# A change to a kernel

A Trainium2 kernel in Tile. Each change is traced through the code before it is run; then its result is given, and at the end why.

## The inputs

From the reference program:

~~~python
D_MODEL = 1024
BATCH = 1
SEQ = 2048
DEPTH = 1
D_MIX = D_MODEL
S5_WIDTH = D_MIX // 4
S5_GROUP = 16
S5_GROUPS = S5_WIDTH // S5_GROUP
S5_STATE = 64
S5_MIN_DECAY = 1e-4
GLA_WIDTH = D_MIX // 2
GLA_HEADS = 4
GLA_DV = GLA_WIDTH // GLA_HEADS
GLA_DK = GLA_DV // 2
GLA_KEY_WIDTH = GLA_HEADS * GLA_DK
GLA_GATE_RANK = 16
GLA_TAU = 16.0
GLA_CHUNK = 64
LRU_WIDTH = D_MIX - S5_WIDTH - GLA_WIDTH
LRU_BLOCKS = 8
LRU_BLOCK = LRU_WIDTH // LRU_BLOCKS
LRU_CONV = 4
LRU_C = 8.0
D_FF = 4 * D_MODEL
DEEPNORM_ALPHA = (2 * DEPTH) ** 0.25
DEEPNORM_BETA = (8 * DEPTH) ** -0.25
LN_EPS = 1e-5
RMS_EPS = 1e-6
SPLIT_SIZES = (S5_WIDTH, GLA_KEY_WIDTH, GLA_KEY_WIDTH, GLA_WIDTH, GLA_WIDTH,
               GLA_GATE_RANK, LRU_WIDTH, LRU_WIDTH)
D_IN = sum(SPLIT_SIZES)
kernel_name = 'hymba_style_s5_gla_rglru_deepnorm'
_first_inputs = setup_inputs
_narrow_inputs = setup_inputs
~~~

## The kernel

This version passes the check below. Parts that the changes do not touch are left out, as marked.

~~~python
import math
from contextlib import ExitStack
import concourse.bass as bass
import concourse.tile as tile
from concourse import mybir
from concourse.masks import make_identity
from concourse._compat import with_exitstack
F32 = mybir.dt.float32
F32R = mybir.dt.float32r
I32 = mybir.dt.int32
AF = mybir.ActivationFunctionType
ALU = mybir.AluOpType
P = 128
SEQ = 2048
D = 1024
KD = D // P
DFF = 4096
ALPHA = 2.0 ** 0.25
LN_EPS = 1e-5
RMS_EPS = 1e-6
TAU_INV = 1.0 / 16.0
BLK = 512
NBLK = SEQ // BLK
C_U, C_Q, C_K, C_V, C_R, C_GZ, C_LX, C_LG = 0, 256, 512, 768, 1280, 1792, 1808, 2064
NCH = SEQ // 8
# ... lines 26 to 33 left out
):
    nc = tc.nc
    V, S, G, T = nc.vector, nc.scalar, nc.gpsimd, nc.tensor
    PSUM = bass.MemoryType.PSUM
    xf = x[0]
    of = out[0]
    w_in_v = w_in[0].rearrange("(k p) c -> p k c", p=P)
    w1_v = mlp_w1[0].rearrange("(k p) f -> p k f", p=P)
    def load(dst, src):
        nc.sync.dma_start(dst, src)
    def store(dst, src):
        nc.sync.dma_start(dst, src)
    def gload(dst, src):
        nc.gpsimd.dma_start(dst, src)
    gstore = gload
    const = ctx.enter_context(tc.tile_pool(name="const", bufs=1))
    dram = ctx.enter_context(tc.tile_pool(name="dram", bufs=1, space=bass.MemoryType.DRAM))
    actp = ctx.enter_context(tc.tile_pool(name="actp", bufs=1))
    wp = ctx.enter_context(tc.tile_pool(name="wp", bufs=4))
    rowp = ctx.enter_context(tc.tile_pool(name="rowp", bufs=2))
    wst = ctx.enter_context(tc.tile_pool(name="wst", bufs=2))
    gbp = ctx.enter_context(tc.tile_pool(name="gbp", bufs=2))
    smallp = ctx.enter_context(tc.tile_pool(name="smallp", bufs=4))
    psp = ctx.enter_context(tc.tile_pool(name="psp", bufs=1, space=PSUM))
    PS_BUFS = {"mm": 3, "tp": 1, "gla": 2, "s5": 1, "lru": 1}
    def psum(tag, shape, nm):
        return psp.tile(shape, F32, tag=tag, name=nm, bufs=PS_BUFS[tag])
    ring = ["mm", "gla", "mm", "s5", "mm", "gla", "lru"]
    ring_at = [0]
    def psum_any(shape, nm):
        ring_at[0] = (ring_at[0] + 1) % len(ring)
        return psum(ring[ring_at[0]], shape, nm)
    h_d = dram.tile([SEQ, D], F32, name="h_d")
    mix_d = dram.tile([KD, P, SEQ], F32, name="mix_d")
    u_d = dram.tile([SEQ, 256], F32, name="u_d")
    y_d = dram.tile([SEQ, 256], F32, name="y_d")
    s5w_d = dram.tile([P, 16, 5, P], F32, name="s5w_d")
    tab_d = dram.tile([P, 16, 2, NCH + 1], F32, name="tab_d")
    ident = const.tile([P, P], F32, name="ident")
    make_identity(nc, ident)
    cst = const.tile([P, 8], F32, name="cst")
    for i, v in enumerate((1.0, -0.5, -1.0, 0.5)):
        G.memset(cst[:, i:i + 1], v)
    one_c, mhalf_c, mone_c, half_c = (cst[:, i:i + 1] for i in range(4))
    act = actp.tile([P, 2, KD, 2, BLK], F32R, name="act")
    def f(ap):
        return ap.bitcast(F32)
    def split(pair, src):
        S.activation(pair[:, 0], src, AF.Copy)
        V.tensor_tensor(pair[:, 1], src, f(pair[:, 0]), op=ALU.subtract)
    def ln_gb(g_ap, b_ap, nm):
        g_t = gbp.tile([P, D], F32, tag="gb", name=f"g_{nm}")
        b_t = gbp.tile([P, D], F32, tag="gb", name=f"b_{nm}")
        load(g_t, g_ap.partition_broadcast(P))
        load(b_t, b_ap.partition_broadcast(P))
        return g_t, b_t
    def ln_row(r, gb, nm):
        st = smallp.tile([P, 2, 6], F32, tag="lnst", name=f"st_{nm}")
        for c in range(2):
            V.bn_stats(st[:, c, :], r[:, c * 512:(c + 1) * 512])
        mv = smallp.tile([P, 2], F32, tag="lnmv", name=f"mv_{nm}")
        V.bn_aggr(mv, st)
        rs = smallp.tile([P, 2], F32, tag="lnrs", name=f"rs_{nm}")
        V.tensor_scalar(rs[:, 0:1], mv[:, 1:2], LN_EPS, None, op0=ALU.add)
        G.tensor_tensor(rs[:, 1:2], rs[:, 0:1], mhalf_c, op=ALU.pow)
        V.scalar_tensor_tensor(r, r, mv[:, 0:1], gb[0], op0=ALU.subtract, op1=ALU.mult)
        V.scalar_tensor_tensor(r, r, rs[:, 1:2], gb[1], op0=ALU.mult, op1=ALU.add)
    def rows_to_act(r, half, t, nm):
        for kh in range(2):
            tp = psum("tp", [P, 4, P], f"tp_{nm}_{kh}")
            for j in range(4):
                k = 4 * kh + j
                T.transpose(tp[:, j, :], r[:, k * P:(k + 1) * P], ident)
            hi = act[:, half, 4 * kh:4 * kh + 4, 0, t * P:(t + 1) * P]
            lo = act[:, half, 4 * kh:4 * kh + 4, 1, t * P:(t + 1) * P]
            S.activation(hi, tp, AF.Copy)
            V.tensor_tensor(lo, tp, f(hi), op=ALU.subtract)
    def col2(ap, nm):
        t = const.tile([P, 2], F32, name=nm)
        load(t, ap.rearrange("(c p) -> p c", p=P))
        return t
    gb_in = ln_gb(ln_in_g, ln_in_b, "in")
    def fill_act(b):
        for t in range(4):
            tok = b * BLK + t * P
            r = rowp.tile([P, D], F32, tag="row", name=f"xr_{b}_{t}")
            load(r, xf[tok:tok + P, :])
            ln_row(r, gb_in, f"in{b}_{t}")
            store(h_d[tok:tok + P, :], r)
            rows_to_act(r, b % 2, t, f"h{b}_{t}")
    def unit(shape, srcs, nm):
        st = wst.tile([P] + shape, F32, tag="wst", name=f"st_{nm}")
        for ix, src in srcs:
            load(st[ix], src)
        pr = wp.tile([P, 2] + shape, F32R, tag="w", name=f"w_{nm}")
        split(pr, st)
        return pr
    ALL = slice(None)
    def unit_in(c0, w, k0=0, nk=KD, nm="w", c1=None, w1n=0):
        srcs = [((ALL, ALL, slice(0, w)), w_in_v[:, k0:k0 + nk, c0:c0 + w])]
        if w1n:
            srcs.append(((ALL, ALL, slice(w, w + w1n)), w_in_v[:, k0:k0 + nk, c1:c1 + w1n]))
        return unit([nk, w + w1n], srcs, nm)
    def lru_params():
        pr = {}
        pr["cb"] = col2(lru_conv_b[0], "lcb")
        pr["br"] = col2(lru_b_r[0], "lbr")
        pr["bi"] = col2(lru_b_i[0], "lbi")
        cw = const.tile([P, 2, 4], F32, name="lcw")
        for ct in range(2):
            for j in range(4):
                load(cw[:, ct, j:j + 1], lru_conv_w[0][j, ct * P:(ct + 1) * P].rearrange("(p o) -> p o", o=1))
        pr["cw"] = cw
        bd = const.tile([P, 2, 2, P], F32, name="lbd")
        V.memset(bd, 0.0)
        for wi, w in enumerate((lru_w_r, lru_w_i)):
            for blk in range(8):
                ct, q = divmod(blk, 4)
                load(bd[32 * q:32 * q + 32, ct, wi, 32 * q:32 * q + 32], w[0][blk])
        pr["bd"] = bd
        lam = col2(lru_lambda[0], "llam")
        e = const.tile([P, 2], F32, name="lru_e")
        w_ = const.tile([P, 8], F32, name="lru_w")
        V.tensor_scalar(w_[:, 0:2], lam, -1.0, None, op0=ALU.mult)
        V.tensor_tensor(w_[:, 2:4], lam, w_[:, 0:2], op=ALU.min)
        exp_acc(e, w_[:, 2:4], const, "lru", (P, 2))
        V.tensor_scalar(w_[:, 4:6], e, 2.0, None, op0=ALU.add)
        V.reciprocal(w_[:, 4:6], w_[:, 4:6])
        V.tensor_tensor(w_[:, 4:6], w_[:, 4:6], e, op=ALU.mult)
        z = w_[:, 4:6]
        V.tensor_tensor(w_[:, 6:8], z, z, op=ALU.mult)
        z2 = w_[:, 6:8]
        q_ = const.tile([P, 2], F32, name="lru_q")
        cf = [2.0 / (2 * i + 1) for i in range(8)]
        V.tensor_scalar(q_, z2, cf[7], None, op0=ALU.mult)
        for i in range(6, 0, -1):
            V.scalar_tensor_tensor(q_, q_, cf[i], z2, op0=ALU.add, op1=ALU.mult)
        V.scalar_tensor_tensor(q_, q_, cf[0], z, op0=ALU.add, op1=ALU.mult)
        c4 = const.tile([P, 2], F32, name="lru_c4")
        V.tensor_scalar(w_[:, 0:2], w_[:, 0:2], 0.0, None, op0=ALU.max)
        V.tensor_tensor(c4, q_, w_[:, 0:2], op=ALU.add)
        V.tensor_scalar(c4, c4, 4.0, None, op0=ALU.mult)
        pr["c4"] = c4
        c8n = const.tile([P, 2], F32, name="lru_c8n")
        V.tensor_scalar(c8n, c4, -2.0, None, op0=ALU.mult)
        pr["c8n"] = c8n
        carry = const.tile([P, 2], F32, name="lru_carry")
        V.memset(carry, 0.0)
        pr["carry"] = carry
        return pr
    MAGIC = 12582912.0
    def exp_acc(dst, src, pool, nm, shape):
        a = [pool.tile(list(shape), F32, name=f"ea{i}_{nm}") for i in range(4)]
        ni = pool.tile(list(shape), I32, name=f"eai_{nm}")
        xc, n, r, p = a
        V.tensor_scalar(xc, src, -88.0, 88.3, op0=ALU.max, op1=ALU.min)
        V.tensor_scalar(n, xc, 1.0 / math.log(2.0), MAGIC, op0=ALU.mult, op1=ALU.add)
        V.tensor_scalar(n, n, MAGIC, None, op0=ALU.subtract)
# ... lines 192 to 196 left out
        V.tensor_scalar(ni, n, 127.0, 8388608.0, op0=ALU.add, op1=ALU.mult)
        V.tensor_scalar(p, p, 1.0, None, op0=ALU.add)
        V.tensor_tensor(dst, p, ni.bitcast(F32), op=ALU.mult)
    def gla_params():
        pr = {}
        bg = const.tile([P, 2], F32, name="gbg")
        load(bg, gla_b_gate[0].rearrange("(c p) -> p c", p=P))
        pr["bg"] = bg
        ng = const.tile([P, 1], F32, name="gng")
        load(ng, gla_norm_g[0].rearrange("(p o) -> p o", o=1))
        pr["ng"] = ng
        wgu = const.tile([16, 256], F32, name="wgu")
        load(wgu, gla_w_gate_up[0])
        pr["wgu"] = wgu
        cm = const.tile([P, 4, 64], F32, name="cmask")
# ... lines 212 to 214 left out
        mk = const.tile([P, 1, 1, 64], I32, name="mk")
        mf = const.tile([P, 64], F32, name="mf")
# ... lines 217 to 222 left out
        lz = const.tile([P, 4, 2, 64], F32, name="lz")
        scb = const.tile([P, 2, 2, P], F32, name="scb")
        kz = const.tile([P, 2, 2, P], F32, name="kz")
# ... lines 226 to 231 left out
    s5["rho"] = const.tile([P, 16], F32, name="s5rho")
    s5["carry"] = const.tile([P, 16], F32, name="s5carry")
    s5["apr"] = const.tile([P, 16, 9], F32, name="s5apr")
    s5["api"] = const.tile([P, 16, 9], F32, name="s5api")
    s5["bb1"] = None
    def dup_load(dst, src_pg):
        load(dst[0:64], src_pg)
        load(dst[64:128], src_pg)
    def s5_setup1(pool):
        def t16(nm):
            return pool.tile([P, 16], F32, name=f"s5_{nm}")
        def TT(o_, a, b, op):
            V.tensor_tensor(o_, a, b, op=op)
# ... lines 245 to 250 left out
        lrdt, th, mag = t16("lrdt"), t16("th"), t16("mag")
# ... lines 252 to 257 left out
        V.tensor_scalar(n, n, MAGIC, None, op0=ALU.subtract)
# ... lines 259 to 265 left out
        V.scalar_tensor_tensor(sp, sp, 1.0, r, op0=ALU.add, op1=ALU.mult)
# ... lines 267 to 269 left out
        V.tensor_scalar(cp, cp, 1.0, None, op0=ALU.add)
        ni = pool.tile([P, 16], I32, name="s5_ni")
        b0 = pool.tile([P, 16], I32, name="s5_b0")
        b1 = pool.tile([P, 16], I32, name="s5_b1")
# ... lines 274 to 276 left out
        V.tensor_scalar(b0, ni, 1, None, op0=ALU.bitwise_and)
# ... lines 278 to 281 left out
        V.tensor_scalar(b1, ni, 2, None, op0=ALU.bitwise_and)
# ... lines 283 to 285 left out
        V.tensor_scalar(n, n, 1.0, None, op0=ALU.add)
        V.tensor_copy(ni, n)
        V.tensor_scalar(b1, ni, 2, None, op0=ALU.bitwise_and)
# ... lines 289 to 312 left out
        fr, fi, den, am1 = t16("fr"), t16("fi"), t16("den"), t16("am1")
# ... lines 314 to 317 left out
        V.tensor_scalar(am1, ar, 1.0, None, op0=ALU.subtract)
# ... lines 319 to 327 left out
        b_1 = pool.tile([P, 16, 16], F32, name="s5_b1t")
        b_2 = pool.tile([P, 16, 16], F32, name="s5_b2t")
        tb = pool.tile([P, 16, 16], F32, name="s5_tb")
# ... lines 331 to 347 left out
        for hf in range(2):
            for o_, (a, b) in ((c1p, (s5_c_re, s5_c_im)), (c2p, (s5_c_im, s5_c_re))):
                ct_ = pool.tile([P, P], F32, tag="s5_cst", name="s5_cst")
# ... lines 351 to 357 left out
        lb = pool.tile([P, 16, 2, 17], F32, name="s5_lb")
        la = pool.tile([P, 16, 2, 17], F32, name="s5_la")
        wp_ = pool.tile([P, 16, 2, 8], F32, name="s5_wp")
        wq_ = pool.tile([P, 16, 2, 8], F32, name="s5_wq")
        def square(oc, os, ic, is_):
            TT(t1, ic, ic, ALU.mult)
            TT(t2, is_, is_, ALU.mult)
            TT(z, ic, is_, ALU.mult)
            TT(oc, t1, t2, ALU.subtract)
            V.tensor_scalar(os, z, 2.0, None, op0=ALU.mult)
        for _ in range(3):
            square(cs, sn, cs, sn)
        for lst in (lb, la):
# ... lines 371 to 375 left out
            while m < 16:
                src = lst[:, :, :, 1:m + 1]
                cm = lst[:, :, 0:1, m:m + 1].to_broadcast([P, 16, 2, m])
                sm = lst[:, :, 1:2, m:m + 1].to_broadcast([P, 16, 2, m])
                TT(wp_[:, :, :, 0:m], src, cm, ALU.mult)
                TT(wq_[:, :, :, 0:m], src, sm, ALU.mult)
                TT(lst[:, :, 0, m + 1:2 * m + 1], wp_[:, :, 0, 0:m], wq_[:, :, 1, 0:m], ALU.subtract)
                TT(lst[:, :, 1, m + 1:2 * m + 1], wp_[:, :, 1, 0:m], wq_[:, :, 0, 0:m], ALU.add)
                m *= 2
            if lst is lb:
                V.tensor_copy(cs, lb[:, :, 0, 16])
                V.tensor_copy(sn, lb[:, :, 1, 16])
            yield
        for g in range(16):
            tb4 = pool.tile([P, 2, NCH + 1], F32, tag="s5_tab", name="s5_tab")
            p_ = pool.tile([P, 16, 16], F32, tag="s5_p", name="s5_p")
            q_ = pool.tile([P, 16, 16], F32, tag="s5_q", name="s5_q")
            shp = [P, 16, 16]
            bc = lb[:, g, 0, 0:16].unsqueeze(1).to_broadcast(shp)
            bs = lb[:, g, 1, 0:16].unsqueeze(1).to_broadcast(shp)
            ac = la[:, g, 0, 0:16].unsqueeze(2).to_broadcast(shp)
            as_ = la[:, g, 1, 0:16].unsqueeze(2).to_broadcast(shp)
            oc = tb4[:, 0, 0:NCH].rearrange("p (a b) -> p a b", b=16)
            os = tb4[:, 1, 0:NCH].rearrange("p (a b) -> p a b", b=16)
            G.tensor_tensor(p_, ac, bc, op=ALU.mult)
            G.tensor_tensor(q_, as_, bs, op=ALU.mult)
            G.tensor_tensor(oc, p_, q_, op=ALU.subtract)
            G.tensor_tensor(p_, ac, bs, op=ALU.mult)
            G.tensor_tensor(q_, as_, bc, op=ALU.mult)
            V.scalar_tensor_tensor(os, p_, -1.0, q_, op0=ALU.mult, op1=ALU.subtract)
            V.tensor_copy(tb4[:, 0, NCH:NCH + 1], la[:, g, 0, 16:17])
            V.tensor_scalar(tb4[:, 1, NCH:NCH + 1], la[:, g, 1, 16:17], -1.0, None, op0=ALU.mult)
            store(tab_d[:, g], tb4)
            if g % 2 == 1:
                yield
    def s5_setup2(pool):
        def TT(o_, a, b, op):
            V.tensor_tensor(o_, a, b, op=op)
        bb1, bb2, c1p, c2p = s5["bb1"], s5["bb2"], s5["c1p"], s5["c2p"]
        apr, api = s5["apr"], s5["api"]
        dsk = pool.tile([16, 16], F32, name="s5_dsk")
        load(dsk, s5_d[0].rearrange("(g c) -> c g", c=16))
        aps = pool.tile([P, 16, 9], F32, name="s5_aps")
        V.tensor_copy(aps, api)
        V.tensor_scalar(aps[0:64], aps[0:64], -1.0, None, op0=ALU.mult)
        for bt in range(8):
            gs = slice(2 * bt, 2 * bt + 2)
            w5 = pool.tile([P, 2, 5, P], F32, tag="s5_w5", name="s5_w5", bufs=2)
            xa = pool.tile([P, 2, 8, 16], F32, tag="s5_xa", name="s5_xa")
            xb = pool.tile([P, 2, 9, 16], F32, tag="s5_xb", name="s5_xb")
            o1 = pool.tile([P, 2, 9, 16], F32, tag="s5_o1", name="s5_o1")
# ... lines 427 to 436 left out
            xr = pool.tile([P, 2, 8, 16], F32, tag="s5_xr", name="s5_xr")
# ... lines 438 to 461 left out
            for j in range(2):
                g = 2 * bt + j
                T.matmul(tps[:, j, :], bb1[:, g, :], o1[:, j, 0:8].rearrange("p d c -> p (d c)"),
                         start=True, stop=True)
            tf = pool.tile([16, 2, P], F32, tag="s5_tf", name="s5_tf")
            V.tensor_copy(tf, tps)
# ... lines 468 to 472 left out
            for i in range(8):
                load(w5[16 * i:16 * i + 16, :, 2, 16 * i:P], tf[:, :, 0:P - 16 * i])
            store(s5w_d[:, gs], w5)
            yield
    gla = {}
    lru = {}
    def lru_unit(b, ct, xl, lg):
        pr = lru["p"]
        for s in range(2):
            o = 256 * s
            nm = f"{b}_{ct}_{s}"
            xc = lru["pool"].tile([P, 256], F32, tag="l_xc", name=f"xc_{nm}")
            V.tensor_scalar(xc, xl[:, o + 3:o + 259], pr["cw"][:, ct, 3:4], pr["cb"][:, ct:ct + 1],
                            op0=ALU.mult, op1=ALU.add)
            for j in range(3):
                V.scalar_tensor_tensor(xc, xl[:, o + j:o + j + 256], pr["cw"][:, ct, j:j + 1], xc,
                                       op0=ALU.mult, op1=ALU.add)
            ps = psum("lru", [P, 2, 256], f"lps_{nm}")
            for wi in range(2):
                T.matmul(ps[:, wi, :], pr["bd"][:, ct, wi, :], xc, start=True, stop=True)
            rt = lru["pool"].tile([P, 256], F32, tag="l_r", name=f"lr_{nm}")
            gi = lru["pool"].tile([P, 256], F32, tag="l_gi", name=f"lgi_{nm}")
            pt = lru["pool"].tile([P, 256], F32, tag="l_p", name=f"lp_{nm}")
            S.activation(rt, ps[:, 0, :], AF.Sigmoid, bias=pr["br"][:, ct:ct + 1])
            S.activation(gi, ps[:, 1, :], AF.Sigmoid, bias=pr["bi"][:, ct:ct + 1])
            S.activation(pt, rt, AF.Exp, scale=pr["c8n"][:, ct:ct + 1])
            S.activation(rt, rt, AF.Tanh, scale=pr["c4"][:, ct:ct + 1])
            V.tensor_tensor(xc, xc, gi, op=ALU.mult)
            S.activation(gi, rt, AF.Sqrt)
            V.scalar_tensor_tensor(rt, pt, 1.0, rt, op0=ALU.add, op1=ALU.mult)
            V.scalar_tensor_tensor(xc, pt, 1.0, xc, op0=ALU.add, op1=ALU.mult)
            V.tensor_scalar(rt, rt, -1.0, 1.0, op0=ALU.mult, op1=ALU.add)
            V.tensor_tensor(xc, xc, gi, op=ALU.mult)
            V.tensor_tensor_scan(gi, rt, xc, pr["carry"][:, ct:ct + 1], op0=ALU.mult, op1=ALU.add)
            V.tensor_copy(pr["carry"][:, ct:ct + 1], gi[:, 255:256])
            V.tensor_tensor(gi, gi, lg[:, o:o + 256], op=ALU.mult)
            tok = b * BLK + o
            gstore(mix_d[6 + ct][:, tok:tok + 256], gi)
    def gla_unit(b, hp, s, q, k, v, gzT, sr, st):
        pr = gla["p"]
        pool = gla["pool"]
        o = 256 * s
        nm = f"{b}_{hp}_{s}"
        pg = psum("gla", [P, 256], f"pg_{nm}")
        T.matmul(pg, pr["wgu"][:, hp * P:hp * P + P], gzT[0:16, o:o + 256], start=True, stop=True)
        a_ = pool.tile([P, 256], F32, tag="g_a", name=f"ga_{nm}")
        b_ = pool.tile([P, 256], F32, tag="g_b", name=f"gb_{nm}")
        c_ = pool.tile([P, 256], F32, tag="g_c", name=f"gc_{nm}")
        d_ = pool.tile([P, 256], F32, tag="g_d", name=f"gd_{nm}")
        bg = pr["bg"][:, hp:hp + 1]
        warm = smallp.tile([P, 1], F32, tag="g_warm", name=f"warm_{nm}")
        S.activation(c_, pg, AF.Abs, bias=bg)
        S.activation(warm, one_c, AF.Ln)
        V.tensor_scalar(b_, pg, bg, 0.0, op0=ALU.add, op1=ALU.min)
        S.activation(c_, c_, AF.Exp, scale=-1.0)
        S.activation(c_, c_, AF.Ln, bias=one_c)
        V.tensor_tensor(b_, b_, c_, op=ALU.subtract)
        V.tensor_tensor_scan(a_, pr["cm"].rearrange("p c i -> p (c i)"), b_, 0.0, op0=ALU.mult, op1=ALU.add)
        av = a_.rearrange("p (c i) -> p c i", i=64)
        S.activation(c_, a_, AF.Exp, scale=TAU_INV)
        S.activation(d_, a_, AF.Exp, scale=-TAU_INV)
        V.tensor_tensor(b_.rearrange("p (c i) -> p c i", i=64), av[:, :, 63:64].to_broadcast([P, 4, 64]), av,
                        op=ALU.subtract)
        S.activation(b_, b_, AF.Exp, scale=TAU_INV)
        dec = smallp.tile([P, 4], F32, tag="g_dec", name=f"dec_{nm}")
        S.activation(dec, av[:, :, 63], AF.Exp, scale=TAU_INV)
        lz = pr["lz"]
        for h in range(2):
            rows = slice(64 * h, 64 * h + 64)
            V.tensor_tensor(lz[rows, :, h, :], q[rows, o:o + 256].rearrange("p (c i) -> p c i", i=64),
                            c_[rows].rearrange("p (c i) -> p c i", i=64), op=ALU.mult)
        V.tensor_tensor(d_, d_, k[:, o:o + 256], op=ALU.mult)
        V.tensor_tensor(b_, b_, k[:, o:o + 256], op=ALU.mult)
        ps = psum("gla", [P, 2, 2, 64], f"gps_{nm}")
# ... lines 547 to 566 left out
        for c in range(4):
            states.append(st)
            ns = pool.tile([P, P], F32, tag=f"g_s", name=f"gs_{nm}_{c}", bufs=6)
# ... lines 570 to 584 left out
        ss = smallp.tile([P, 4], F32, tag="g_ss", name=f"ss_{nm}")
        on = pool.tile([P, 2, 2, P], F32, tag="g_on", name=f"on_{nm}")
# ... lines 587 to 590 left out
        G.tensor_tensor(ss, ss, mhalf_c.to_broadcast([P, 4]), op=ALU.pow)
# ... lines 592 to 597 left out
        mo = pool.tile([P, 2, 256], F32, tag="g_mo", name=f"mo_{nm}")
        tok = b * BLK + o
# ... lines 600 to 604 left out
    def s5_batch(sb, bt):
        pool = s5["pool"]
        nm = f"{sb}_{bt}"
        t0 = sb * 1024
        k0 = sb * P
        w5 = pool.tile([P, 2, 5, P], F32, tag="s_w5", name=f"w5_{nm}", bufs=2)
        gload(w5, s5w_d[:, 2 * bt:2 * bt + 2])
        tb = pool.tile([P, 2, 2, P + 1], F32, tag="s_tab", name=f"tab_{nm}", bufs=2)
        gload(tb, tab_d[:, 2 * bt:2 * bt + 2, :, k0:k0 + P + 1])
        uk = pool.tile([P, 8, 32], F32, tag="s_u", name=f"uk_{nm}", bufs=2)
        gload(uk, u_d[t0:t0 + 1024, 32 * bt:32 * bt + 32].rearrange("(k j) c -> k j c", j=8))
        ug = pool.tile([P, 2, 8, 16], F32, tag="s_ug", name=f"ug_{nm}")
        S.activation(ug.rearrange("k g j c -> k j g c"), uk.rearrange("k j (g c) -> k j g c", c=16), AF.Copy)
        tp = psum("s5", [P, 2, P], f"utp_{nm}")
        for j in range(2):
            T.transpose(tp[:, j, :], ug[:, j].rearrange("k j c -> k (j c)"), ident)
        uT = pool.tile([P, 2, P], F32, tag="s_uT", name=f"uT_{nm}")
        S.activation(uT, tp, AF.Copy)
        ps = psum("s5", [P, 2, 2, P], f"sw_{nm}")
# ... lines 624 to 626 left out
        m1 = pool.tile([P, 2, P], F32, tag="s_m1", name=f"m1_{nm}")
        m2 = pool.tile([P, 2, P], F32, tag="s_m2", name=f"m2_{nm}")
        gt = pool.tile([P, 2, P + 1], F32, tag="s_g", name=f"gt_{nm}")
        V.tensor_tensor(m1, ps[:, 0], tb[:, :, 0, 1:P + 1], op=ALU.mult)
        V.tensor_tensor(m2, ps[:, 1], tb[:, :, 1, 1:P + 1], op=ALU.mult)
        V.tensor_tensor(m1, m1, m2, op=ALU.add)
# ... lines 633 to 641 left out
        py = psum("s5", [P, 2, P], f"py_{nm}")
# ... lines 643 to 646 left out
        yk = pool.tile([P, 8, 2, 16], F32, tag="s_yk", name=f"yk_{nm}")
# ... lines 648 to 651 left out
    def s5_glu(sb, q):
        pool = s5["pool"]
        if True:
# ... lines 655 to 657 left out
            for t in range(2):
                yr = pool.tile([P, 256], F32, tag="s_ug", name=f"yr_{nm}")
# ... lines 660 to 662 left out
            yT = pool.tile([P, 2, 256], F32, tag="s_yT", name=f"yT_{nm}")
# ... lines 664 to 669 left out
            sg = pool.tile([P, 2, 256], F32, tag="s_sg", name=f"sg_{nm}")
            S.activation(sg, ps, AF.Sigmoid)
            V.tensor_tensor(sg, sg, yT, op=ALU.mult)
            for ct in range(2):
                gstore(mix_d[ct][:, tok:tok + 256], sg[:, ct, :])
    def mm3(ps, lhs, rhs, first, last):
        T.matmul(ps, lhs[0], rhs[0], start=first, stop=False)
        T.matmul(ps, lhs[0], rhs[1], start=False, stop=False)
        T.matmul(ps, lhs[1], rhs[0], start=False, stop=last)
    def proj_T(units, half, nm):
        ps = psum("mm", [P, BLK], f"pz_{nm}")
        i = 0
        for un, k0, nk in units:
            for k in range(nk):
                mm3(ps, (un[:, 0, k, :], un[:, 1, k, :]),
                    (act[:, half, k0 + k, 0, :], act[:, half, k0 + k, 1, :]), i == 0, i == KD - 1)
                i += 1
        return ps
    def proj_rows(units, half, t, n, nm):
        ps = psum("mm", [P, n], f"pr_{nm}")
        i = 0
        tk = slice(t * P, t * P + P)
        for un, k0, nk in units:
            for k in range(nk):
                mm3(ps, (act[:, half, k0 + k, 0, tk], act[:, half, k0 + k, 1, tk]),
                    (un[:, 0, k, :], un[:, 1, k, :]), i == 0, i == KD - 1)
                i += 1
        return ps
    zpool = tc.tile_pool(name="glap", bufs=1)
    gpool = zpool.__enter__()
    lpool_cm = tc.tile_pool(name="lrup", bufs=1)
# ... lines 701 to 706 left out
    wglu = const.tile([P, 2, 256], F32, name="wglu")
    load(wglu, s5_w_glu[0].rearrange("(h p) c -> p h c", p=P))
    s5["wglu"] = wglu
    def s5_work():
        with tc.tile_pool(name="s5su0", bufs=1) as su0:
            for nm in ("bb1", "bb2", "c1p", "c2p"):
                s5[nm] = su0.tile([P, 16, 16], F32, name=f"s5{nm}")
            with tc.tile_pool(name="s5su1", bufs=1) as su1:
                yield from s5_setup1(su1)
            with tc.tile_pool(name="s5su2", bufs=1) as su2:
                yield from s5_setup2(su2)
        with tc.tile_pool(name="s5p", bufs=1) as s5["pool"]:
# ... lines 719 to 727 left out
    s5_gen = s5_work()
    def background(n=1):
        for _ in range(n):
            next(s5_gen, None)
# ... lines 732 to 734 left out
    def evac_lx(b, ct, ps):
        xl = lpool.tile([P, BLK + 3], F32, tag="l_x", name=f"xl_{b}_{ct}", bufs=1)
        if b == 0:
            V.memset(xl[:, 0:3], 0.0)
        else:
            V.tensor_copy(xl[:, 0:3], lru_halo[ct])
        S.activation(xl[:, 3:BLK + 3], ps, AF.Copy)
        ha = smallp.tile([P, 3], F32, tag=f"l_halo{ct}", name=f"halo_{b}_{ct}", bufs=2)
        V.tensor_copy(ha, xl[:, BLK:BLK + 3])
        lru_halo[ct] = ha
        return xl
    def col_lru(sb, ct):
        ux = unit_in(C_LX + ct * P, P, nm=f"lx{ct}_{sb}")
        ug = unit_in(C_LG + ct * P, P, nm=f"lg{ct}_{sb}")
        def do(half):
            b = 2 * sb + half
            xl = evac_lx(b, ct, proj_T([(ux, 0, KD)], half, f"lx{ct}_{b}"))
            pg = proj_T([(ug, 0, KD)], half, f"lg{ct}_{b}")
            lg = lpool.tile([P, BLK], F32, tag="l_g", name=f"lg_{b}_{ct}")
            S.activation(lg, pg, AF.Gelu_apprx_tanh)
            lru_unit(b, ct, xl, lg)
        return do
    def col_v(sb, hp):
        c0 = C_V + 256 * hp
        if hp == 0:
            units = [(unit_in(c0, 256, k0, nk, f"v0_{sb}_{k0}", C_GZ, 16), k0, nk)
                     for k0, nk in ((0, 3), (3, 3), (6, 2))]
        else:
            units = [(unit_in(c0, 256, k0, 4, f"v1_{sb}_{k0}"), k0, 4) for k0 in (0, 4)]
        def do(half):
            b = 2 * sb + half
            v = gpool.tile([P, 4, 256], F32, tag="g_v", name=f"v_{b}_{hp}", bufs=2)
            z["v", b, hp] = v
            if hp == 0:
                gr = gpool.tile([P, 4, 16], F32, tag="g_gr", name=f"gr_{b}")
                gzp = psum("gla", [16, BLK], f"gzp_{b}")
            for t in range(4):
                ps = proj_rows(units, half, t, 272 if hp == 0 else 256, f"v{hp}_{b}_{t}")
                S.activation(v[:, t, :], ps[:, 0:256], AF.Copy)
                if hp == 0:
                    S.activation(gr[:, t, :], ps[:, 256:272], AF.Copy)
            if hp == 0:
                for t in range(4):
                    T.transpose(gzp[:, t * P:t * P + P], gr[:, t, :], ident)
                gzT = gpool.tile([16, BLK], F32, tag="g_gz", name=f"gzT_{b}", bufs=2)
                S.activation(gzT, gzp, AF.Copy)
                z["gz", b] = gzT
        return do
    def col_qk(sb, hp):
        uq = unit_in(C_Q + hp * P, P, nm=f"q{hp}_{sb}")
        uk = unit_in(C_K + hp * P, P, nm=f"k{hp}_{sb}")
        def do(half):
            b = 2 * sb + half
            for nm, un, sc in (("q", uq, 0.125), ("k", uk, 1.0)):
                ps = proj_T([(un, 0, KD)], half, f"{nm}{hp}_{b}")
                t = gpool.tile([P, BLK], F32, tag=f"g_{nm}", name=f"{nm}_{b}_{hp}", bufs=2)
                S.activation(t, ps, AF.Copy, scale=sc)
                z[nm, b, hp] = t
        return do
    def col_r(sb, hp):
        us = [unit_in(C_R + (2 * hp + h) * P, P, nm=f"r{2 * hp + h}_{sb}") for h in range(2)]
        def do(half):
            b = 2 * sb + half
            sr = []
            for h in range(2):
                ps = proj_T([(us[h], 0, KD)], half, f"r{2 * hp + h}_{b}")
                t = gpool.tile([P, BLK], F32, tag="g_sr", name=f"sr_{b}_{hp}_{h}", bufs=2)
                S.activation(t, ps, AF.Silu)
                sr.append(t)
            for s in range(2):
                gstate[hp] = gla_unit(b, hp, s, z["q", b, hp], z["k", b, hp], z["v", b, hp], z["gz", b], sr,
                                      gstate[hp])
                background()
        return do
    def col_u(sb):
        units = [(unit_in(C_U, 256, k0, 4, f"u_{sb}_{k0}"), k0, 4) for k0 in (0, 4)]
        def do(half):
            b = 2 * sb + half
            for t in range(4):
                ps = proj_rows(units, half, t, 256, f"u_{b}_{t}")
                ur = smallp.tile([P, 256], F32, tag="u_row", name=f"ur_{b}_{t}", bufs=2)
                S.activation(ur, ps, AF.Copy)
                tok = b * BLK + t * P
                gstore(u_d[tok:tok + P, :], ur)
            if half == 1:
                z["u", sb] = True
        return do
    def group(sb, cols, between=None):
        for half in range(2):
            for do in cols:
                do(half)
                background(nbg[sb])
            if between is not None:
                between(half)
    nbg = (2, 1)
    g0 = [col_qk(0, 0), col_u(0)]
    fill_act(1)
    for sb in range(2):
        group(sb, g0 if sb == 0 else [col_qk(sb, 0), col_u(sb)])
        group(sb, [col_v(sb, 0)])
        group(sb, [col_r(sb, 0)])
        group(sb, [col_v(sb, 1)])
        group(sb, [col_qk(sb, 1)])
        group(sb, [col_r(sb, 1)])
        group(sb, [col_lru(sb, 0), col_lru(sb, 1)], (lambda half: fill_act(2 + half)) if sb == 0 else None)
    for _ in s5_gen:
# ... lines 841 to 843 left out
    accp = ctx.enter_context(tc.tile_pool(name="accp", bufs=8))
    hidp = ctx.enter_context(tc.tile_pool(name="hidp", bufs=6))
    accs = {}
    def load_mix(b):
        half = b % 2
        for k in range(0, KD, 2):
            st = wst.tile([P, 2, BLK], F32, tag="wst", name=f"mx_{b}_{k}")
            load(st, mix_d[k:k + 2, :, b * BLK:(b + 1) * BLK].rearrange("k p t -> p k t"))
            S.activation(act[:, half, k:k + 2, 0, :], st, AF.Copy)
            V.tensor_tensor(act[:, half, k:k + 2, 1, :], st, f(act[:, half, k:k + 2, 0, :]), op=ALU.subtract)
    def out_proj(b, gb):
        half = b % 2
        rws = []
        for t in range(4):
            r = accp.tile([P, D], F32, tag="acc", name=f"acc_{b}_{t}")
            tok = b * BLK + t * P
            load(r, h_d[tok:tok + P, :])
            rws.append(r)
        for dh in range(2):
            ds_ = slice(dh * 512, dh * 512 + 512)
            pss = [psum_any([P, 512], f"po_{b}_{dh}_{t}") for t in range(4)]
            for kk in range(4):
                un = unit([2, 512], [((ALL,), w_out[0][kk * 256:(kk + 1) * 256, ds_].rearrange(
                    "(k p) d -> p k d", p=P))], f"wo_{b}_{dh}_{kk}")
                for k2 in range(2):
                    k = 2 * kk + k2
                    for t in range(4):
                        tk = slice(t * P, t * P + P)
                        mm3(pss[t], (act[:, half, k, 0, tk], act[:, half, k, 1, tk]),
                            (un[:, 0, k2, :], un[:, 1, k2, :]), k == 0, k == KD - 1)
            for t in range(4):
                V.scalar_tensor_tensor(rws[t][:, ds_], rws[t][:, ds_], ALPHA, pss[t], op0=ALU.mult, op1=ALU.add)
        for t in range(4):
            ln_row(rws[t], gb, f"ln1_{b}_{t}")
        accs[b] = rws
    def h1_to_act(b):
        for t in range(4):
            rows_to_act(accs[b][t], b % 2, t, f"h1T{b}_{t}")
    FB = 256
    NFB = DFF // FB
    def mlp(sb, at_end):
        gb2 = None
        for fb in range(NFB):
            hid = {}
            w1u = []
            for fi in range(2):
                c0 = fb * FB + fi * P
                w1u.append(unit([KD, P], [((ALL,), w1_v[:, :, c0:c0 + P])], f"w1_{sb}_{fb}_{fi}"))
            for th in range(2):
                for fi in range(2):
                    ps = psum_any([P, BLK], f"ph_{sb}_{fb}_{th}_{fi}")
                    for k in range(KD):
                        mm3(ps, (w1u[fi][:, 0, k, :], w1u[fi][:, 1, k, :]),
                            (act[:, th, k, 0, :], act[:, th, k, 1, :]), k == 0, k == KD - 1)
                    hd = hidp.tile([P, 2, BLK], F32R, tag="hid", name=f"hid_{sb}_{fb}_{th}_{fi}")
                    rl = hidp.tile([P, BLK], F32, tag="rl", name=f"rl_{sb}_{fb}_{th}_{fi}", bufs=2)
                    S.activation(rl, ps, AF.Relu)
                    S.activation(hd[:, 0], rl, AF.Square)
                    V.tensor_tensor(rl, rl, rl, op=ALU.mult)
                    V.tensor_tensor(hd[:, 1], rl, f(hd[:, 0]), op=ALU.subtract)
                    hid[th, fi] = hd
                if fb == 0 and th == 0:
                    h1_to_act(2 * sb + 1)
            if fb == 0:
                gb2 = ln_gb(ln2_g[0], ln2_b[0], f"ln2_{sb}")
            w2u = []
            for fi in range(2):
                r0 = fb * FB + fi * P
                w2u.append(unit([D], [((ALL,), mlp_w2[0][r0:r0 + P, :])], f"w2_{sb}_{fb}_{fi}"))
            if fb == NFB - 1:
                at_end()
            for t in range(8):
                th, tt = divmod(t, 4)
                acc = accs[2 * sb + th][tt]
                tk = slice(tt * P, tt * P + P)
                for dh in range(2):
                    ds_ = slice(dh * 512, dh * 512 + 512)
                    ps = psum_any([P, 512], f"pf_{sb}_{fb}_{t}_{dh}")
                    for fi in range(2):
                        hd = hid[th, fi]
                        mm3(ps, (hd[:, 0, tk], hd[:, 1, tk]), (w2u[fi][:, 0, ds_], w2u[fi][:, 1, ds_]),
                            fi == 0, fi == 1)
                    if fb == 0:
                        V.scalar_tensor_tensor(acc[:, ds_], acc[:, ds_], ALPHA, ps, op0=ALU.mult, op1=ALU.add)
                    else:
                        V.tensor_tensor(acc[:, ds_], acc[:, ds_], ps, op=ALU.add)
                if fb == NFB - 1:
                    tok = sb * 1024 + t * P
                    ln_row(acc, gb2, f"ln2_{sb}_{t}")
                    store(of[tok:tok + P, :], acc)
    load_mix(0)
    load_mix(1)
# ... lines 936 to 939 left out
    def next_mix():
        load_mix(2)
        load_mix(3)
# ... lines 943 to 948 left out
_INS = ['x', 'ln_in_g', 'ln_in_b', 'w_in', 's5_lambda_re', 's5_lambda_im', 's5_log_dt',
# ... lines 950 to 953 left out
_OUTS = [((1, 2048, 1024), 'float32')]
def kernel(**inputs):
# ... lines 956 to 962 left out
    for name in _INS:
        a = _np.ascontiguousarray(inputs[name])
        arrays[f"in_{name}_dram"] = a
        args.append(nc.dram_tensor(f"in_{name}_dram", a.shape, _mybir.dt.from_np(a.dtype), kind="ExternalInput").ap())
    for i, (shape, dtype) in enumerate(_OUTS):
        dt = _mybir.dt.from_np(_np.dtype(dtype))
        args.append(nc.dram_tensor(f"out_{i}_dram", shape, dt, kind="ExternalOutput").ap())
# ... lines 970 to 975 left out
~~~

## The check

Each version is built for the chip and then run in the instruction-level simulator with its race detector on. The run must end, and the outputs must be finite and agree with the reference within bounds. A version can fail by a data race, a semaphore race, a deadlock, NaN or inf, wrong values, a read of memory that it has not written, or a refusal by the build. The simulator fills memory that was never written with NaN and refuses most reads of bytes that still belong to an earlier tile. Tile gives a tile its slot at its first write; tiles of one tag take their slots in the order in which the code first writes them, while other ready work may be reordered; a deadlock over slots is found when the kernel is built. The race detector takes semaphore waits and drains, with what follows from them, as order. Queue order serves between TensorE's matmuls and transposes, except in the row-tile case below; on another engine it does not order a compute instruction's write after an earlier compute instruction's read, whatever the distance. It also counts as data races, when nothing orders them, two engines on one PSUM bank and 32-partition quadrant, reads included; two matmuls from different row tiles of one tiling mode into one bank and quadrant; and two Pool instructions in which different Q7 cores both read or both write the same 16 partitions, the cores being counted from each operand's start partition. A wait on an engine's compute instruction covers its earlier compute instructions. Most reads of SBUF or PSUM bytes last written under another tensor's name are refused, padding included.

## Change 1, to the kernel above

~~~diff
--- before.py
+++ after.py
@@ -49,7 +49,7 @@
     const = ctx.enter_context(tc.tile_pool(name="const", bufs=1))
     dram = ctx.enter_context(tc.tile_pool(name="dram", bufs=1, space=bass.MemoryType.DRAM))
     actp = ctx.enter_context(tc.tile_pool(name="actp", bufs=1))
-    wp = ctx.enter_context(tc.tile_pool(name="wp", bufs=4))
+    wp = ctx.enter_context(tc.tile_pool(name="wp", bufs=7))
     rowp = ctx.enter_context(tc.tile_pool(name="rowp", bufs=2))
     wst = ctx.enter_context(tc.tile_pool(name="wst", bufs=2))
     gbp = ctx.enter_context(tc.tile_pool(name="gbp", bufs=2))
@@ -129,11 +129,16 @@
         split(pr, st)
         return pr
     ALL = slice(None)
-    def unit_in(c0, w, k0=0, nk=KD, nm="w", c1=None, w1n=0):
-        srcs = [((ALL, ALL, slice(0, w)), w_in_v[:, k0:k0 + nk, c0:c0 + w])]
-        if w1n:
-            srcs.append(((ALL, ALL, slice(w, w + w1n)), w_in_v[:, k0:k0 + nk, c1:c1 + w1n]))
-        return unit([nk, w + w1n], srcs, nm)
+    def units_k(view, c0, w, nm, nk, c1=None, w1n=0):
+        res = []
+        for k0 in range(0, KD, nk):
+            srcs = [((ALL, ALL, slice(0, w)), view[:, k0:k0 + nk, c0:c0 + w])]
+            if w1n:
+                srcs.append(((ALL, ALL, slice(w, w + w1n)), view[:, k0:k0 + nk, c1:c1 + w1n]))
+            res.append((unit([nk, w + w1n], srcs, f"{nm}_{k0}"), k0, nk))
+        return res
+    def unit_in(c0, w, nm="w", **kw):
+        return units_k(w_in_v, c0, w, nm, 512 // w, **kw)
     def lru_params():
         pr = {}
         pr["cb"] = col2(lru_conv_b[0], "lcb")
@@ -386,6 +391,8 @@
                 V.tensor_copy(cs, lb[:, :, 0, 16])
                 V.tensor_copy(sn, lb[:, :, 1, 16])
             yield
+        lan = pool.tile([P, 16, 2, 17], F32, name="s5_lan")
+        V.tensor_scalar(lan, la, -1.0, None, op0=ALU.mult)
         for g in range(16):
             tb4 = pool.tile([P, 2, NCH + 1], F32, tag="s5_tab", name="s5_tab")
             p_ = pool.tile([P, 16, 16], F32, tag="s5_p", name="s5_p")
@@ -393,18 +400,18 @@
             shp = [P, 16, 16]
             bc = lb[:, g, 0, 0:16].unsqueeze(1).to_broadcast(shp)
             bs = lb[:, g, 1, 0:16].unsqueeze(1).to_broadcast(shp)
-            ac = la[:, g, 0, 0:16].unsqueeze(2).to_broadcast(shp)
-            as_ = la[:, g, 1, 0:16].unsqueeze(2).to_broadcast(shp)
+            ac, as_, acn, asn = (t_[:, g, c_, 0:16].unsqueeze(2).to_broadcast(shp)
+                                 for t_ in (la, lan) for c_ in range(2))
             oc = tb4[:, 0, 0:NCH].rearrange("p (a b) -> p a b", b=16)
             os = tb4[:, 1, 0:NCH].rearrange("p (a b) -> p a b", b=16)
             G.tensor_tensor(p_, ac, bc, op=ALU.mult)
-            G.tensor_tensor(q_, as_, bs, op=ALU.mult)
-            G.tensor_tensor(oc, p_, q_, op=ALU.subtract)
-            G.tensor_tensor(p_, ac, bs, op=ALU.mult)
-            G.tensor_tensor(q_, as_, bc, op=ALU.mult)
-            V.scalar_tensor_tensor(os, p_, -1.0, q_, op0=ALU.mult, op1=ALU.subtract)
-            V.tensor_copy(tb4[:, 0, NCH:NCH + 1], la[:, g, 0, 16:17])
-            V.tensor_scalar(tb4[:, 1, NCH:NCH + 1], la[:, g, 1, 16:17], -1.0, None, op0=ALU.mult)
+            G.tensor_tensor(q_, asn, bs, op=ALU.mult)
+            G.tensor_tensor(oc, p_, q_, op=ALU.add)
+            G.tensor_tensor(p_, acn, bs, op=ALU.mult)
+            G.tensor_tensor(q_, asn, bc, op=ALU.mult)
+            G.tensor_tensor(os, p_, q_, op=ALU.add)
+            G.tensor_scalar(tb4[:, 0, NCH:NCH + 1], la[:, g, 0, 16:17], 1.0, None, op0=ALU.mult)
+            G.tensor_scalar(tb4[:, 1, NCH:NCH + 1], lan[:, g, 1, 16:17], 1.0, None, op0=ALU.mult)
             store(tab_d[:, g], tb4)
             if g % 2 == 1:
                 yield
@@ -478,23 +485,24 @@
     lru = {}
     def lru_unit(b, ct, xl, lg):
         pr = lru["p"]
-        for s in range(2):
-            o = 256 * s
-            nm = f"{b}_{ct}_{s}"
-            xc = lru["pool"].tile([P, 256], F32, tag="l_xc", name=f"xc_{nm}")
-            V.tensor_scalar(xc, xl[:, o + 3:o + 259], pr["cw"][:, ct, 3:4], pr["cb"][:, ct:ct + 1],
+        if True:
+            o = 0
+            nm = f"{b}_{ct}"
+            xc = lru["pool"].tile([P, BLK], F32, tag="l_xc", name=f"xc_{nm}")
+            V.tensor_scalar(xc, xl[:, o + 3:o + 3 + BLK], pr["cw"][:, ct, 3:4], pr["cb"][:, ct:ct + 1],
                             op0=ALU.mult, op1=ALU.add)
             for j in range(3):
-                V.scalar_tensor_tensor(xc, xl[:, o + j:o + j + 256], pr["cw"][:, ct, j:j + 1], xc,
+                V.scalar_tensor_tensor(xc, xl[:, o + j:o + j + BLK], pr["cw"][:, ct, j:j + 1], xc,
                                        op0=ALU.mult, op1=ALU.add)
-            ps = psum("lru", [P, 2, 256], f"lps_{nm}")
+            ps = []
             for wi in range(2):
-                T.matmul(ps[:, wi, :], pr["bd"][:, ct, wi, :], xc, start=True, stop=True)
-            rt = lru["pool"].tile([P, 256], F32, tag="l_r", name=f"lr_{nm}")
-            gi = lru["pool"].tile([P, 256], F32, tag="l_gi", name=f"lgi_{nm}")
-            pt = lru["pool"].tile([P, 256], F32, tag="l_p", name=f"lp_{nm}")
-            S.activation(rt, ps[:, 0, :], AF.Sigmoid, bias=pr["br"][:, ct:ct + 1])
-            S.activation(gi, ps[:, 1, :], AF.Sigmoid, bias=pr["bi"][:, ct:ct + 1])
+                ps.append(psum("lru", [P, BLK], f"lps_{nm}_{wi}"))
+                T.matmul(ps[wi], pr["bd"][:, ct, wi, :], xc, start=True, stop=True)
+            rt = lru["pool"].tile([P, BLK], F32, tag="l_r", name=f"lr_{nm}")
+            gi = lru["pool"].tile([P, BLK], F32, tag="l_gi", name=f"lgi_{nm}")
+            pt = lru["pool"].tile([P, BLK], F32, tag="l_p", name=f"lp_{nm}")
+            S.activation(rt, ps[0], AF.Sigmoid, bias=pr["br"][:, ct:ct + 1])
+            S.activation(gi, ps[1], AF.Sigmoid, bias=pr["bi"][:, ct:ct + 1])
             S.activation(pt, rt, AF.Exp, scale=pr["c8n"][:, ct:ct + 1])
             S.activation(rt, rt, AF.Tanh, scale=pr["c4"][:, ct:ct + 1])
             V.tensor_tensor(xc, xc, gi, op=ALU.mult)
@@ -504,10 +512,10 @@
             V.tensor_scalar(rt, rt, -1.0, 1.0, op0=ALU.mult, op1=ALU.add)
             V.tensor_tensor(xc, xc, gi, op=ALU.mult)
             V.tensor_tensor_scan(gi, rt, xc, pr["carry"][:, ct:ct + 1], op0=ALU.mult, op1=ALU.add)
-            V.tensor_copy(pr["carry"][:, ct:ct + 1], gi[:, 255:256])
-            V.tensor_tensor(gi, gi, lg[:, o:o + 256], op=ALU.mult)
+            V.tensor_copy(pr["carry"][:, ct:ct + 1], gi[:, BLK - 1:BLK])
+            V.tensor_tensor(gi, gi, lg, op=ALU.mult)
             tok = b * BLK + o
-            gstore(mix_d[6 + ct][:, tok:tok + 256], gi)
+            gstore(mix_d[6 + ct][:, tok:tok + BLK], gi)
     def gla_unit(b, hp, s, q, k, v, gzT, sr, st):
         pr = gla["p"]
         pool = gla["pool"]
@@ -522,7 +530,7 @@
         bg = pr["bg"][:, hp:hp + 1]
         warm = smallp.tile([P, 1], F32, tag="g_warm", name=f"warm_{nm}")
         S.activation(c_, pg, AF.Abs, bias=bg)
-        S.activation(warm, one_c, AF.Ln)
+        S.activation(warm, c_[:, 0:1], AF.Ln, bias=one_c)
         V.tensor_scalar(b_, pg, bg, 0.0, op0=ALU.add, op1=ALU.min)
         S.activation(c_, c_, AF.Exp, scale=-1.0)
         S.activation(c_, c_, AF.Ln, bias=one_c)
@@ -748,19 +756,16 @@
         ug = unit_in(C_LG + ct * P, P, nm=f"lg{ct}_{sb}")
         def do(half):
             b = 2 * sb + half
-            xl = evac_lx(b, ct, proj_T([(ux, 0, KD)], half, f"lx{ct}_{b}"))
-            pg = proj_T([(ug, 0, KD)], half, f"lg{ct}_{b}")
+            xl = evac_lx(b, ct, proj_T(ux, half, f"lx{ct}_{b}"))
+            pg = proj_T(ug, half, f"lg{ct}_{b}")
             lg = lpool.tile([P, BLK], F32, tag="l_g", name=f"lg_{b}_{ct}")
             S.activation(lg, pg, AF.Gelu_apprx_tanh)
             lru_unit(b, ct, xl, lg)
         return do
     def col_v(sb, hp):
         c0 = C_V + 256 * hp
-        if hp == 0:
-            units = [(unit_in(c0, 256, k0, nk, f"v0_{sb}_{k0}", C_GZ, 16), k0, nk)
-                     for k0, nk in ((0, 3), (3, 3), (6, 2))]
-        else:
-            units = [(unit_in(c0, 256, k0, 4, f"v1_{sb}_{k0}"), k0, 4) for k0 in (0, 4)]
+        kw = dict(c1=C_GZ, w1n=16) if hp == 0 else {}
+        units = unit_in(c0, 256, nm=f"v{hp}_{sb}", **kw)
         def do(half):
             b = 2 * sb + half
             v = gpool.tile([P, 4, 256], F32, tag="g_v", name=f"v_{b}_{hp}", bufs=2)
@@ -786,7 +791,7 @@
         def do(half):
             b = 2 * sb + half
             for nm, un, sc in (("q", uq, 0.125), ("k", uk, 1.0)):
-                ps = proj_T([(un, 0, KD)], half, f"{nm}{hp}_{b}")
+                ps = proj_T(un, half, f"{nm}{hp}_{b}")
                 t = gpool.tile([P, BLK], F32, tag=f"g_{nm}", name=f"{nm}_{b}_{hp}", bufs=2)
                 S.activation(t, ps, AF.Copy, scale=sc)
                 z[nm, b, hp] = t
@@ -797,7 +802,7 @@
             b = 2 * sb + half
             sr = []
             for h in range(2):
-                ps = proj_T([(us[h], 0, KD)], half, f"r{2 * hp + h}_{b}")
+                ps = proj_T(us[h], half, f"r{2 * hp + h}_{b}")
                 t = gpool.tile([P, BLK], F32, tag="g_sr", name=f"sr_{b}_{hp}_{h}", bufs=2)
                 S.activation(t, ps, AF.Silu)
                 sr.append(t)
@@ -807,7 +812,7 @@
                 background()
         return do
     def col_u(sb):
-        units = [(unit_in(C_U, 256, k0, 4, f"u_{sb}_{k0}"), k0, 4) for k0 in (0, 4)]
+        units = unit_in(C_U, 256, nm=f"u_{sb}")
         def do(half):
             b = 2 * sb + half
             for t in range(4):
@@ -819,24 +824,35 @@
             if half == 1:
                 z["u", sb] = True
         return do
-    def group(sb, cols, between=None):
+    nbg = (2, 1)
+    def group(sb, col):
         for half in range(2):
-            for do in cols:
-                do(half)
-                background(nbg[sb])
-            if between is not None:
-                between(half)
-    nbg = (2, 1)
-    g0 = [col_qk(0, 0), col_u(0)]
-    fill_act(1)
+            col(half)
+            background(nbg[sb])
+    def group2(sb, mk1, mk2, between):
+        mk1()(0)
+        background(nbg[sb])
+        c2 = mk2()
+        c2(0)
+        background(nbg[sb])
+        between(0)
+        c2(1)
+        background(nbg[sb])
+        mk1()(1)
+        background(nbg[sb])
+        between(1)
     for sb in range(2):
-        group(sb, g0 if sb == 0 else [col_qk(sb, 0), col_u(sb)])
-        group(sb, [col_v(sb, 0)])
-        group(sb, [col_r(sb, 0)])
-        group(sb, [col_v(sb, 1)])
-        group(sb, [col_qk(sb, 1)])
-        group(sb, [col_r(sb, 1)])
-        group(sb, [col_lru(sb, 0), col_lru(sb, 1)], (lambda half: fill_act(2 + half)) if sb == 0 else None)
+        group2(sb, lambda: col_u(sb), lambda: col_qk(sb, 0), lambda half: fill_act(1) if sb + half == 0 else None)
+        group(sb, col_v(sb, 0))
+        group(sb, col_r(sb, 0))
+        group(sb, col_v(sb, 1))
+        group(sb, col_qk(sb, 1))
+        group(sb, col_r(sb, 1))
+        if sb == 0:
+            group2(sb, lambda: col_lru(sb, 0), lambda: col_lru(sb, 1), lambda half: fill_act(2 + half))
+        else:
+            group(sb, col_lru(sb, 0))
+            group(sb, col_lru(sb, 1))
     for _ in s5_gen:
         pass
     lpool_cm.__exit__(None, None, None)
@@ -846,11 +862,11 @@
     accs = {}
     def load_mix(b):
         half = b % 2
-        for k in range(0, KD, 2):
-            st = wst.tile([P, 2, BLK], F32, tag="wst", name=f"mx_{b}_{k}")
-            load(st, mix_d[k:k + 2, :, b * BLK:(b + 1) * BLK].rearrange("k p t -> p k t"))
-            S.activation(act[:, half, k:k + 2, 0, :], st, AF.Copy)
-            V.tensor_tensor(act[:, half, k:k + 2, 1, :], st, f(act[:, half, k:k + 2, 0, :]), op=ALU.subtract)
+        for k in range(KD):
+            st = wst.tile([P, BLK], F32, tag="wst", name=f"mx_{b}_{k}")
+            load(st, mix_d[k][:, b * BLK:(b + 1) * BLK])
+            S.activation(act[:, half, k, 0, :], st, AF.Copy)
+            V.tensor_tensor(act[:, half, k, 1, :], st, f(act[:, half, k, 0, :]), op=ALU.subtract)
     def out_proj(b, gb):
         half = b % 2
         rws = []
@@ -862,15 +878,12 @@
         for dh in range(2):
             ds_ = slice(dh * 512, dh * 512 + 512)
             pss = [psum_any([P, 512], f"po_{b}_{dh}_{t}") for t in range(4)]
-            for kk in range(4):
-                un = unit([2, 512], [((ALL,), w_out[0][kk * 256:(kk + 1) * 256, ds_].rearrange(
-                    "(k p) d -> p k d", p=P))], f"wo_{b}_{dh}_{kk}")
-                for k2 in range(2):
-                    k = 2 * kk + k2
+            for k in range(KD):
+                    un = unit([512], [((ALL,), w_out[0][k * P:(k + 1) * P, ds_])], f"wo_{b}_{dh}_{k}")
                     for t in range(4):
                         tk = slice(t * P, t * P + P)
                         mm3(pss[t], (act[:, half, k, 0, tk], act[:, half, k, 1, tk]),
-                            (un[:, 0, k2, :], un[:, 1, k2, :]), k == 0, k == KD - 1)
+                            (un[:, 0], un[:, 1]), k == 0, k == KD - 1)
             for t in range(4):
                 V.scalar_tensor_tensor(rws[t][:, ds_], rws[t][:, ds_], ALPHA, pss[t], op0=ALU.mult, op1=ALU.add)
         for t in range(4):
@@ -888,13 +901,15 @@
             w1u = []
             for fi in range(2):
                 c0 = fb * FB + fi * P
-                w1u.append(unit([KD, P], [((ALL,), w1_v[:, :, c0:c0 + P])], f"w1_{sb}_{fb}_{fi}"))
+                w1u.append(units_k(w1_v, c0, P, f"w1_{sb}_{fb}_{fi}", 4))
             for th in range(2):
                 for fi in range(2):
                     ps = psum_any([P, BLK], f"ph_{sb}_{fb}_{th}_{fi}")
-                    for k in range(KD):
-                        mm3(ps, (w1u[fi][:, 0, k, :], w1u[fi][:, 1, k, :]),
-                            (act[:, th, k, 0, :], act[:, th, k, 1, :]), k == 0, k == KD - 1)
+                    for un, k0, nk in w1u[fi]:
+                        for kk in range(nk):
+                            k = k0 + kk
+                            mm3(ps, (un[:, 0, kk, :], un[:, 1, kk, :]),
+                                (act[:, th, k, 0, :], act[:, th, k, 1, :]), k == 0, k == KD - 1)
                     hd = hidp.tile([P, 2, BLK], F32R, tag="hid", name=f"hid_{sb}_{fb}_{th}_{fi}")
                     rl = hidp.tile([P, BLK], F32, tag="rl", name=f"rl_{sb}_{fb}_{th}_{fi}", bufs=2)
                     S.activation(rl, ps, AF.Relu)
@@ -909,7 +924,8 @@
             w2u = []
             for fi in range(2):
                 r0 = fb * FB + fi * P
-                w2u.append(unit([D], [((ALL,), mlp_w2[0][r0:r0 + P, :])], f"w2_{sb}_{fb}_{fi}"))
+                w2u.append([unit([512], [((ALL,), mlp_w2[0][r0:r0 + P, 512 * dh:512 * dh + 512])],
+                                 f"w2_{sb}_{fb}_{fi}_{dh}") for dh in range(2)])
             if fb == NFB - 1:
                 at_end()
             for t in range(8):
@@ -921,7 +937,7 @@
                     ps = psum_any([P, 512], f"pf_{sb}_{fb}_{t}_{dh}")
                     for fi in range(2):
                         hd = hid[th, fi]
-                        mm3(ps, (hd[:, 0, tk], hd[:, 1, tk]), (w2u[fi][:, 0, ds_], w2u[fi][:, 1, ds_]),
+                        mm3(ps, (hd[:, 0, tk], hd[:, 1, tk]), (w2u[fi][dh][:, 0], w2u[fi][dh][:, 1]),
                             fi == 0, fi == 1)
                     if fb == 0:
                         V.scalar_tensor_tensor(acc[:, ds_], acc[:, ds_], ALPHA, ps, op0=ALU.mult, op1=ALU.add)
~~~

### Trace

1. Hunks, in order.
- `wp` bufs 4→7, tag "w".
- `units_k`/`unit_in`: weights cut along k with `nk = 512 // w`; tags "wst", "w".
- `lan = -la`, new tile in `su1`; table loop moved to GpSimd; `p_`, `q_`, `tb4`.
- `lru_unit`: 512 wide, two "lru" PSUM tiles, tags l_xc, l_r, l_gi, l_p doubled.
- `warm` reads `c_[:, 0:1]`.
- `col_lru`, `col_v`, `col_qk`, `col_r`, `col_u`: take unit lists.
- `group`/`group2`: new order, `fill_act(1)` moved, weights loaded twice.
- `load_mix`: one k per "wst" tile.
- `out_proj`: one `[512]` unit per k.
- `mlp`: w1 in two units per fi, w2 in two units per fi.

2. Unit shapes. w=128: nk=4, k0=0,4, two tiles `[P,2,4,128]`, 4096 B. w=256: nk=2, k0=0,2,4,6, four tiles. With the gate, `[P,2,2,272]` is 4352 B. `proj_T`/`proj_rows` loop `for un, k0, nk in units`, so i runs 0..7 and `i == KD - 1` stops on k=7; `act[:, half, k0 + k]` covers all eight chunks. `unit_in(C_LX + ct * P, P, nm=...)` fits the new signature.

3. SBUF. "w": before 4×8192=32768 B; after 7×4352=30464 B. "wst": 2×4096 before, 2×2176 after, −3840 B. The lru tags grow 4×1024=4096 B. `lan` is 16·2·17·4=2176 B. Net: −2304−3840+4096+2176=+128 B while `su1` is open, less alignment effects. The full total cannot be formed, since s5 pools are partly left out. In the MLP phase the space only shrinks. PSUM: "lru" stays one 2 KiB bank, 3+1+2+1+1=8 banks.

4. Can the "w" slots deadlock in phase one? With 7 slots, tile n needs a release among the earlier ones, and first writes follow code order. For sb=0: `col_u` tiles 0–3, read by `do(0)` only; `col_qk` 4–7, where 7 takes tile 0's slot, whose readers are all earlier in code. After `c2(1)`, `mk1()` makes tiles 8–11, which need 1–4; tile 4's last reader is in `c2(1)`, already issued. Each column has four tiles (`col_r`: 2×2, `col_lru`: 2×2), created only after the previous column's last reader. At most four tiles have readers still to come, under 7, so no cycle forms here.

5. MLP slots. Per fb: four w1 tiles, read by th=0,1; four w2 tiles come after those matmuls in code. The fourth w2 tile is the eighth, taking the slot of the first w1 tile, whose last matmul is at th=1, fi=0. Those matmuls need "hid" (4 of 6), "rl" and PSUM ring slots that earlier code frees. At fb=15, `at_end()` runs `load_mix`, which uses only "wst" and act, after the w1 matmuls. `out_proj`: each `un` is read by four mm3 groups directly after creation; the `pss` count is four as before, and the ring sequence keeps its call order. Lines 936–939 and 943–948 are left out.

6. "lru" bank with bufs=1 and two tiles. Code order: matmul ps[0], matmul ps[1], Sigmoid(ps[0]), Sigmoid(ps[1]). Does matmul 1 wait on a reader issued later? Yes: ps[1] gets its slot at first write, which needs ps[0] released, after `S.activation(rt, ps[0], AF.Sigmoid...)`. That activation needs matmul 0, `br`, and the "l_r" slot, whose prior tile's readers lie in the previous unit. It does not need matmul 1. ScalarE work ahead of it (Gelu into `lg`) needs `pg`, whose matmuls precede. Ready work may be reordered, so the Sigmoid is placed before matmul 1. No cycle. The slot release orders the ScalarE read before TensorE's rewrite of the bank. Each output is 512 fp32 columns, the one-bank limit in the Trainium skill, "PSUM — Partial Sum Buffer".

7. LRU indices. `xl` is `[P, 515]`; reads are 3:515 and j:j+512 for j≤2, all inside. `evac_lx` writes 0:3 and 3:515. Carry comes from `gi[:, 511:512]`. Order per ct: for sb=0, (ct0,b0), (ct1,b0), (ct1,b1), (ct0,b1); sb=1 gives ct0 b2,b3, then ct1 b2,b3. Per ct, b ascends, so `carry[:, ct]` and `lru_halo[ct]` chain properly. Halo tags have bufs=2 per ct; each new halo is written after the old is copied. The store covers `tok:tok+512` of `mix_d[6+ct]`.

8. act halves. `fill_act(1)` runs at `between(0)` for sb=0, before `c2(1)`, the first half-1 read. The call filling half 0 with block 0 is not printed (lines 701–706, 732–734 are left out); the diff does not touch it, and it removes `fill_act(1)` and re-adds it. `fill_act(2)` overwrites half 0 after both lru columns read it, the last half-0 readers of sb=0; `fill_act(3)` follows `mk1()(1)`. For sb=1 the lambda yields None.

9. Background generator. The sb=0 count of `background` calls: first group2 4×2, same as the old 2 halves×2 cols×2; last group2 likewise. sb=1: four calls of one each. The difference: `z["u", sb]` is now set at the fourth call rather than within the same position of the old order; old order qk0,u0,qk1,u1 also set it fourth. Timing is equal. How `s5_work` uses the flag is left out. q/k tiles with bufs=2 hold b0 and b1 until `col_r(sb,0)`, which precedes the next `col_qk`.

10. S5 table. oc = ac·bc + (−as)·bs, equal to before. os = (−ac)·bs + (−as)·bc, equal to −p−q. The last column is la cos ×1 and lan sin ×1. The generator unpacks la0, la1, lan0, lan1 as ac, as_, acn, asn. Is `la` wholly written before `lan` reads it? The doubling writes m+1..2m for m=1,2,4,8, indices 2..16; indices 0 and 1 are set in left-out lines 371–375, and the table reads of 0:16 and 16 in both components need them. `lan` is fully written by VectorE before GpSimd reads. All GpSimd operands are SBUF, start at partition 0 over 128 partitions, so each core keeps its own 16 partitions; the Trainium skill, "GPSIMD Engine Reference", warns only of cross-core reads, and Tile tracks the `p_`/`q_` rewrites. `G.tensor_scalar` with mult is a new form on this engine; the Trainium skill does not say which ALU ops it accepts, a small open risk.

11. `warm`. It reads `c_[:, 0:1]`, just written by Abs on ScalarE, so ln(|x|+1) is finite. The next write, `S.activation(c_, c_, AF.Exp...)`, is a same-engine write after read; both touch tile `c_`, so Tile records that dependency and emits the wait.

12. MLP and out_proj indices. `w_out[0][k*P:(k+1)*P, ds_]` is `[128,512]`; `w2u[fi][dh]` holds columns 512·dh, matching `ds_`. w1: k=k0+kk runs 0..7. `mix_d[k][:, b*512:(b+1)*512]` fills `[P,512]` completely.

13. Weighing. No certain fault is found. The riskiest new access is the second matmul into the single "lru" bank, closed by `S.activation(rt, ps[0], AF.Sigmoid...)` not depending on it. Next come the near-neutral SBUF total and the GpSimd `tensor_scalar`. The forecast is a pass.

Verdict before the run: it passes the check (chance of passing: 72 in 100).

### Result

The version passed the check.

## Why change 1 passed

A near version deadlocked:

~~~text
DeadlockException: Deadlock detected!
Tile xl_0_1_3837 (needed by I-3838, InstMemset from kernel.py::746) is waiting for a slot of tag 'l_x' of pool 'lrup' (bufs=1); all of that tag's slots are held by xl_0_0_3754.
Tile w_u_0_6_360 (needed by I-361, InstActivation from kernel.py::82) is waiting for a slot of tag 'w' of pool 'wp' (bufs=7); all of that tag's slots are held by w_k0_0_0_335, w_k0_0_4_340, w_q0_0_0_325, w_q0_0_4_330, w_u_0_0_345, w_u_0_2_350, w_u_0_4_355.
Tile pr_u_0_3_718 (needed by I-719, InstMatmult from kernel.py::684) is waiting for a slot of tag 'mm' of pool 'psp' (bufs=3); all of that tag's slots are held by pr_u_0_0_634, pr_u_0_1_662, pr_u_0_2_690.
[cut]
~~~

From that version to this one:

~~~diff
--- before.py
+++ after.py
@@ -825,22 +825,33 @@
                 z["u", sb] = True
         return do
-    def group(sb, cols, between=None):
+    nbg = (2, 1)
+    def group(sb, col):
         for half in range(2):
-            for do in cols:
-                do(half)
-                background(nbg[sb])
-            if between is not None:
-                between(half)
-    nbg = (2, 1)
-    g0 = [col_qk(0, 0), col_u(0)]
-    fill_act(1)
+            col(half)
+            background(nbg[sb])
+    def group2(sb, mk1, mk2, between):
+        mk1()(0)
+        background(nbg[sb])
+        c2 = mk2()
+        c2(0)
+        background(nbg[sb])
+        between(0)
+        c2(1)
+        background(nbg[sb])
+        mk1()(1)
+        background(nbg[sb])
+        between(1)
     for sb in range(2):
-        group(sb, g0 if sb == 0 else [col_qk(sb, 0), col_u(sb)])
-        group(sb, [col_v(sb, 0)])
-        group(sb, [col_r(sb, 0)])
-        group(sb, [col_v(sb, 1)])
-        group(sb, [col_qk(sb, 1)])
-        group(sb, [col_r(sb, 1)])
-        group(sb, [col_lru(sb, 0), col_lru(sb, 1)], (lambda half: fill_act(2 + half)) if sb == 0 else None)
+        group2(sb, lambda: col_u(sb), lambda: col_qk(sb, 0), lambda half: fill_act(1) if sb + half == 0 else None)
+        group(sb, col_v(sb, 0))
+        group(sb, col_r(sb, 0))
+        group(sb, col_v(sb, 1))
+        group(sb, col_qk(sb, 1))
+        group(sb, col_r(sb, 1))
+        if sb == 0:
+            group2(sb, lambda: col_lru(sb, 0), lambda: col_lru(sb, 1), lambda half: fill_act(2 + half))
+        else:
+            group(sb, col_lru(sb, 0))
+            group(sb, col_lru(sb, 1))
     for _ in s5_gen:
         pass
~~~

The tight place is tag "w", now `bufs=7`. With `nk = 512 // w` every projection column makes four weight tiles, so two columns built together need eight slots. Tiles of one tag are first written in code order (the check's rule, applied to the code), and a slot returns only after the tile's last access, here its last reader.

The near version kept `g0 = [col_qk(0, 0), col_u(0)]` and ran both columns for both halves. The message lists seven holders: four q and k tiles and `w_u_0_0_345`, `w_u_0_2_350`, `w_u_0_4_355`. The eighth, `w_u_0_6_360`, waits. Half 0 of `col_u` needs it for k=6,7. The u holders free only after half 1, the q and k holders only after `col_qk`'s half 1. The three `pr_u` tiles holding all "mm" slots cannot finish, so that half 1 gets no bank. The `l_x` wait likely follows from this. The build gave no program.

Here `group2` runs `mk1()(0)` before `c2 = mk2()`, so tile 7 takes tile 0's slot after all its readers, and `mk1()(1)` reloads only after `c2(1)`. At most four tiles have readers pending. The passing kernel also built two columns together, but with 2+2 tiles in `bufs=4`. The pass settles nothing about the chip.

The trace in hindsight. Step 4 decided it: `col_qk`'s fourth tile "takes tile 0's slot", at most four tiles pending under 7. Step 9 holds in "Timing is equal": in both orders `z["u", sb]` is set in the fourth column call, after 6 generator steps of that group for sb=0 and 3 for sb=1; how `s5_work` uses the flag is in left-out lines. Step 11 is sound. The result settles the SBUF total (step 3) and GpSimd `tensor_scalar` (step 10) for the build and simulator. Steps 5, 8, 9 and 10 rested on left-out lines. Step 13 ranked the "lru" bank riskiest; the near run shows "w" was.

To carry over. When a change cuts weights into more tiles per column, count the tiles of that tag created before their readers finish, for every group that builds two columns together, against the new `bufs`.
